# A change to a kernel

A Trainium2 kernel in raw Bass for eight cores. Each change is traced through the code before it is run; then its result is given, and at the end why.

## The inputs

From the reference program:

~~~python
D_MODEL = 1024
BATCH = 8
SEQ = 4096
DEPTH = 1
MEM_LEN = 256
EPS = 1e-6
LRU_WIDTH = D_MODEL
LRU_HEADS = 8
LRU_HEAD_DIM = LRU_WIDTH // LRU_HEADS
CONV_WIDTH = 4
LRU_C = 8.0
GLA_HEADS = 4
GLA_DV = D_MODEL // 8
GLA_DK = GLA_DV // 2
GLA_V_WIDTH = GLA_HEADS * GLA_DV
GLA_K_WIDTH = GLA_HEADS * GLA_DK
GLA_RANK = 16
GLA_TAU = 16.0
GLA_CHUNK = 64
XA_HEADS = 4
XA_HEAD_DIM = D_MODEL // 8
XA_WIDTH = XA_HEADS * XA_HEAD_DIM
MIX_WIDTH = LRU_WIDTH + GLA_V_WIDTH + XA_WIDTH
IN_SIZES = (LRU_WIDTH, GLA_K_WIDTH, GLA_K_WIDTH, GLA_V_WIDTH, GLA_RANK, XA_WIDTH, MIX_WIDTH)
IN_WIDTH = LRU_WIDTH + 2 * GLA_K_WIDTH + GLA_V_WIDTH + GLA_RANK + XA_WIDTH + MIX_WIDTH
def setup_inputs(seed: int = 0) -> dict:
    key = jax.random.key(seed)
    ks = jax.random.split(key, 20)
    f32 = jnp.float32
    nrm = lambda k, shape, scale: jax.random.normal(k, shape, f32) * scale
    x = jax.random.normal(ks[0], (BATCH, SEQ, D_MODEL), f32)
    mem = jax.random.normal(ks[1], (BATCH, MEM_LEN, D_MODEL), f32)
    norm_g = 1.0 + nrm(ks[2], (DEPTH, D_MODEL), 0.02)
    mem_norm_g = 1.0 + nrm(ks[3], (DEPTH, D_MODEL), 0.02)
    w_in = nrm(ks[4], (DEPTH, D_MODEL, IN_WIDTH), D_MODEL ** -0.5)
    conv_w = nrm(ks[5], (DEPTH, CONV_WIDTH, LRU_WIDTH), CONV_WIDTH ** -0.5)
    conv_b = nrm(ks[6], (DEPTH, LRU_WIDTH), 0.02)
    lru_w_a = nrm(ks[7], (DEPTH, LRU_HEADS, LRU_HEAD_DIM, LRU_HEAD_DIM), LRU_HEAD_DIM ** -0.5)
    lru_b_a = nrm(ks[8], (DEPTH, LRU_HEADS, LRU_HEAD_DIM), 0.02)
    lru_w_i = nrm(ks[9], (DEPTH, LRU_HEADS, LRU_HEAD_DIM, LRU_HEAD_DIM), LRU_HEAD_DIM ** -0.5)
    lru_b_i = nrm(ks[10], (DEPTH, LRU_HEADS, LRU_HEAD_DIM), 0.02)
    a_c = jax.random.uniform(ks[11], (DEPTH, LRU_WIDTH), f32, 0.9, 0.999)
    a0 = a_c ** (1.0 / LRU_C)
    lru_lambda = jnp.log(a0) - jnp.log1p(-a0)
    gla_w_g2 = nrm(ks[12], (DEPTH, GLA_RANK, GLA_K_WIDTH), GLA_RANK ** -0.5)
    gla_b_g = nrm(ks[13], (DEPTH, GLA_K_WIDTH), 0.02)
    gla_norm_g = 1.0 + nrm(ks[14], (DEPTH, GLA_V_WIDTH), 0.02)
    w_mem_kv = nrm(ks[15], (DEPTH, D_MODEL, 2 * XA_WIDTH), D_MODEL ** -0.5)
    w_out = nrm(ks[16], (DEPTH, MIX_WIDTH, D_MODEL), MIX_WIDTH ** -0.5)
    final_norm_g = 1.0 + nrm(ks[17], (D_MODEL,), 0.02)
    return {"x": x, "mem": mem, "norm_g": norm_g, "mem_norm_g": mem_norm_g, "w_in": w_in,
            "conv_w": conv_w, "conv_b": conv_b, "lru_w_a": lru_w_a, "lru_b_a": lru_b_a,
            "lru_w_i": lru_w_i, "lru_b_i": lru_b_i, "lru_lambda": lru_lambda,
            "gla_w_g2": gla_w_g2, "gla_b_g": gla_b_g, "gla_norm_g": gla_norm_g,
            "w_mem_kv": w_mem_kv, "w_out": w_out, "final_norm_g": final_norm_g}
~~~

## The kernel

This version passes the check below. Parts that the changes do not touch are left out, as marked.

~~~python
import contextlib
import numpy as np
import concourse.bass as bass
import concourse.mybir as mybir
from concourse.bass_utils import run_bass_kernel_spmd
F32 = mybir.dt.float32
BF16 = mybir.dt.bfloat16
AF = mybir.ActivationFunctionType
ALU = mybir.AluOpType
D = 1024
SEQ = 4096
NB = 8
MEM = 256
# ... lines 14 to 16 left out
O_LRU, O_Q, O_K, O_V, O_GLR, O_XQ, O_GATE = 0, 1024, 1280, 1536, 2048, 2064, 2576
NPV = 96
PV_CONVW, PV_CONVB, PV_BA, PV_BI, PV_LAM, PV_NG, PV_MNG, PV_GNG = 0, 32, 40, 48, 56, 64, 72, 80
C_ID, C_L, C_RST, NCC = 0, 128, 256, 384
T = 256
NSUB = T // 128
HALF = INW // 2
BIG, SMALL, OB, TB = (0, 1, 2, 3), (4, 5), (6,), (7,)
def build(S):
    NT = S // T
# ... lines 27 to 41 left out
    with contextlib.ExitStack() as es:
        def sb(name, shape, dtype=F32):
            return es.enter_context(nc.sbuf_tensor(name, shape, dtype))
        def sem(name):
            return es.enter_context(nc.semaphore(name))
        W1 = sb("W1", [128, 8, INW], BF16)
        W2 = sb("W2", [128, 16, D], BF16)
        WA = sb("WA", [128, 8, 128], BF16)
        WI = sb("WI", [128, 8, 128], BF16)
# ... lines 51 to 56 left out
        PV = sb("PV", [128, NPV])
        DP = sb("DP", [128, 36])
        WG = sb("WG", [17, 256])
        GLR = sb("GLR", [17, T])
# ... lines 61 to 67 stand in the diff
        PB = [es.enter_context(nc.psum_tensor("pb%d" % i, [128, 512], F32)) for i in range(7)]
        PTB = es.enter_context(nc.psum_tensor("ptb", [128, 1024], BF16))
        with contextlib.ExitStack() as ses:
            def ssb(name, shape, dtype=F32):
                return ses.enter_context(nc.sbuf_tensor(name, shape, dtype))
            STG = [ssb("stg%d" % i, [128, INW]) for i in range(2)]
            WKV = ssb("WKV", [128, 8, D], BF16)
            MEMT = ssb("MEMT", [128, 8, MEM], BF16)
# ... lines 76 to 79 left out
            CST = ssb("CST", [128, NCC])
        XL = [sb("xl%d" % i, [128, D]) for i in range(3)]
        HB = sb("HB", [128, D], BF16)
        HT = [sb("ht%d" % i, [128, 8, T], BF16) for i in range(2)]
# ... lines 84 to 92 stand in the diff
        Liu = sb("Liu", [128, 8, T], BF16)
        Z1 = sb("Z1", [128, 512])
        CUM = sb("CUM", [128, 512])
        QD = sb("QD", [128, 2, T], BF16)
        KD = sb("KD", [128, 2, T], BF16)
# ... lines 98 to 102 left out
        FD = sb("FD", [128, 2, 2])
        OS = sb("OS", [128, 24])
        QX = sb("QX", [128, 4, T], BF16)
        PR = sb("PR", [128, 4, MEM], BF16)
# ... lines 107 to 109 left out
        RS = sb("RS", [128, 8])
        full = [sem("bank_full%d" % i) for i in range(8)]
        free = [sem("bank_free%d" % i) for i in range(8)]
        ld_pv, ld_cst, ld_fgb, ld_wg, ld_mx = sem("ld_pv"), sem("ld_cst"), sem("ld_fgb"), sem("ld_wg"), sem("ld_mx")
        ld_stg = [sem("ld_stg%d" % i) for i in range(2)]
        d_const, a_lam, a_lam2, d_cv, a_cv = sem("d_const"), sem("a_lam"), sem("a_lam2"), sem("d_cv"), sem("a_cv")
        p_init = sem("p_init")
        a_msq, a_mln, a_mrs, a_mhb = sem("a_msq"), sem("a_mln"), sem("a_mrs"), sem("a_mhb")
# ... lines 118 to 124 stand in the diff
        a_f, a_eq, a_ek, d_sbf = sem("a_f"), sem("a_eq"), sem("a_ek"), sem("d_sbf")
        a_gsq, d_os, p_ov, p_or = sem("a_gsq"), sem("d_os"), sem("p_ov"), sem("p_or")
        d_mx, d_rc, d_nrm = sem("d_mx"), sem("d_rc"), sem("d_nrm")
        d_add, d_fin = sem("d_add"), sem("d_fin")
# ... lines 129 to 137 left out
        def filled(key):
            b, n = slot[key]
            return full[b], n
        def released(key):
            b, n = slot[key]
            return free[b], n
# ... lines 144 to 162 left out
        def pv(col):
            return PV[:, col:col + 1]
# ... lines 165 to 176 left out
        def pe_program(e):
# ... lines 178 to 187 left out
            def pair(key, t, col):
                b = begin(key, BIG)
                inproj(b, 0, col, t, False)
                inproj(b, T, col + 128, t, True)
            def tok(key, t, j, col):
                b = begin(key, BIG)
                for dc in range(8):
# ... lines 195 to 200 stand in the diff
            def xq(t, hp):
                pair(("xq", t, hp), t, O_XQ + 256 * hp)
            def glr(t):
                b = begin(("glr", t), BIG)
                inproj(b, 0, O_GLR, t, True, 16)
            def logits(t):
                b = begin(("G", t), BIG)
                e.wait_ge(*released(("glr", t)))
                for kc in range(2):
                    m = e.matmul(out=PB[b][:, kc * T:(kc + 1) * T], lhsT=WG[:, kc * 128:(kc + 1) * 128], rhs=GLR[:, :], start=True, stop=True)
# ... lines 211 to 219 stand in the diff
                for hh in range(2):
                    h = 2 * hp + hh
                    m = e.matmul(out=PB[b][:, hh * MEM:(hh + 1) * MEM], lhsT=QX[:, h, j * 128:(j + 1) * 128], rhs=KT[:, h, :], start=True, stop=True)
                m.then_inc(full[b], 1)
            def ptr(t, j):
                b = begin(("pt", t, j), TB)
                e.wait_ge(d_nrm, NSUB * t + j + 1)
                for i in range(8):
                    m = e.transpose(out=PTB[:, i * 128:(i + 1) * 128], in_=PR[:, i // 2, (i % 2) * 128:(i % 2 + 1) * 128], identity=IDB[:, :])
                m.then_inc(full[b], 1)
            def pvals(t, hp):
# ... lines 231 to 237 left out
            def ktr(t):
# ... lines 239 to 245 left out
            def att(t):
# ... lines 247 to 258 left out
            def gla_o(t, j):
                n = NSUB * t + j
                b = begin(("o", t, j), OB)
                e.wait_ge(*released(("te", t)))
                e.wait_ge(*released(("to", t)))
                e.wait_ge(*released(("v", t, j)))
                if n:
# ... lines 266 to 273 stand in the diff
                e.wait_ge(*released(("kt", t)))
                for h in range(4):
                    kc, hh = h // 2, h % 2
                    m = e.matmul(out=PB[b][hh * 64:(hh + 1) * 64, kc * 128:(kc + 1) * 128], lhsT=KTK[:, j, h * 64:(h + 1) * 64], rhs=VT[j][:, h * 128:(h + 1) * 128], start=True, stop=True)
                m.then_inc(full[b], 1)
            def ytr(t, j):
                b = begin(("yt", t, j), TB)
                e.wait_ge(*released(("o", t, j)))
                for h in range(4):
                    m = e.transpose(out=PTB[:, h * 128:(h + 1) * 128], in_=YG[:, h * 128:(h + 1) * 128], identity=IDB[:, :])
                m.then_inc(full[b], 1)
            def tr(t, j):
# ... lines 286 to 312 left out
            for h in range(4):
                b = begin(("mk", h), BIG)
                for dc in range(8):
                    m = e.matmul(out=PB[b][:, 0:MEM], lhsT=WKV[:, dc, h * 128:(h + 1) * 128], rhs=MEMT[:, dc, :], start=(dc == 0), stop=(dc == 7))
                m.then_inc(full[b], 1)
            for mc in range(2):
                b = begin(("mv", mc), SMALL)
                for dc in range(8):
                    m = e.matmul(out=PB[b][:, :], lhsT=MEMT[:, dc, mc * 128:(mc + 1) * 128], rhs=WKV[:, dc, 512:1024], start=(dc == 0), stop=(dc == 7))
                m.then_inc(full[b], 1)
            e.wait_ge(p_init, 1)
# ... lines 324 to 390 stand in the diff
                i = xbuf[key, t, j]
                if key == "A":
                    e.wait_ge(*x_loaded((key, t, j)))
                else:
                    e.wait_ge(*released(("out", t, j, 1)))
                prev = xuser[i - 1] if i else None
                if prev and prev[0] == "A":
                    e.wait_ge(*filled(("tr", prev[1], prev[2])))
# ... lines 399 to 406 left out
            def sg(t, p):
                b, n = slot["g", t, p]
                e.wait_ge(full[b], n)
                sg_slots_free(e, t)
                e.activation(out=SG[:, 2 * p:2 * p + 2, :], in_=two(PB[b][:, :]), func=AF.Tanh, scale=0.5).then_inc(a_sg, 1)
            def sgt(t, j):
                b, n = slot["gt", t, j]
                e.wait_ge(full[b], n)
                if t:
                    e.wait_ge(*released(("o", t - 1, j)))
                e.activation(out=SGT[j][:, :], in_=PB[b][:, :], func=AF.Tanh, scale=0.5).then_inc(a_sgt, 1)
            def u_copy(t, p):
                b, n = slot["u", t, p]
                e.wait_ge(full[b], n)
                k = 4 * t + p
                if k >= 2:
# ... lines 423 to 428 stand in the diff
                e.wait_ge(full[b], n)
                if t:
                    e.wait_ge(d_scan, n0 - 7)
                e.activation(out=La[:, c, :], in_=PB[b][:, 0:T], func=AF.Tanh, scale=0.5, bias=dp(c)).then_inc(a_tr, 1)
                if n0 >= 2:
                    e.wait_ge(d_liu, n0 - 1)
                e.activation(out=Lti[c % 2][:, :], in_=PB[b][:, T:2 * T], func=AF.Tanh, scale=0.5, bias=dp(8 + c)).then_inc(free[b], 1)
                e.wait_ge(a_tr, n0 + 1)
                e.activation(out=La[:, c, :], in_=La[:, c, :], func=AF.Exp, scale=dp(16 + c), bias=dp(16 + c)).then_inc(a_la, 1)
            def lru_sq(t, half):
                hs = slice(4 * half, 4 * half + 4)
                e.wait_ge(a_la, 8 * t + 4 * half + 4)
# ... lines 441 to 444 left out
            def lru_ln(t, half):
                hs = slice(4 * half, 4 * half + 4)
                e.wait_ge(a_lsq, 2 * t + half + 1)
                e.activation(out=Lm[:, hs, :], in_=Lm[:, hs, :], func=AF.Ln, scale=-0.25, bias=0.25).then_inc(a_ln, 1)
            def lru_root(t, half):
                hs = slice(4 * half, 4 * half + 4)
                e.wait_ge(a_ln, 2 * t + half + 1)
                e.activation(out=Lm[:, hs, :], in_=Lm[:, hs, :], func=AF.Exp, scale=0.5).then_inc(a_ms, 1)
            def qx(t, hp):
                b, n = slot["xq", t, hp]
                e.wait_ge(full[b], n)
                e.activation(out=QX[:, 2 * hp:2 * hp + 2, :], in_=two(PB[b][:, :]), func=AF.Copy).then_inc(free[b], 1)
            def ex(t, j, hp):
# ... lines 458 to 465 left out
            def pt_copy(t, j):
                b, n = slot["pt", t, j]
                e.wait_ge(full[b], n)
                e.activation(out=PT[:, :, j * 128:(j + 1) * 128], in_=PTB[:, :].rearrange("p (c t) -> p c t", c=8), func=AF.Copy).then_inc(free[b], 1)
            def v_copy(t, j):
                b, n = slot["v", t, j]
                e.wait_ge(full[b], n)
                e.activation(out=VT[j][:, :], in_=PB[b][:, :], func=AF.Copy).then_inc(free[b], 1)
            def glr_copy(t):
                b, n = slot["glr", t]
                e.wait_ge(full[b], n)
                e.activation(out=GLR[0:16, :], in_=PB[b][0:16, 0:T], func=AF.Copy).then_inc(free[b], 1)
            def z_exp(t):
                e.wait_ge(d_zc, t + 1)
                e.activation(out=Z1[:, :], in_=Z1[:, :], func=AF.Exp, scale=-1.0).then_inc(a_ze, 1)
            def z_ln(t):
                e.wait_ge(a_ze, t + 1)
                e.activation(out=Z1[:, :], in_=Z1[:, :], func=AF.Ln, bias=1.0).then_inc(a_zl, 1)
            def decays(t):
# ... lines 485 to 491 left out
            def kt_copy(t):
                b, n = slot["kt", t]
                e.wait_ge(full[b], n)
                e.activation(out=KTK[:, :, :], in_=two(PTB[:, 0:512]), func=AF.Copy).then_inc(free[b], 1)
            def gla_sq(t, j):
# ... lines 497 to 502 left out
            def yt_copy(t, j):
                b, n = slot["yt", t, j]
                e.wait_ge(full[b], n)
                sg_slots_free(e, t)
                e.activation(out=SG[:, 8:12, j * 128:(j + 1) * 128], in_=four(PTB[:, 0:512]), func=AF.Copy).then_inc(free[b], 1)
# ... lines 508 to 529 left out
            for mc in range(2):
# ... lines 531 to 539 left out
                e.activation(out=MHB[:, :], in_=MX[:, :], func=AF.Copy, scale=SM[:, 4 + mc:5 + mc]).then_inc(a_mhb, 1)
            for h in range(4):
                b, n = slot["mk", h]
                e.wait_ge(full[b], n)
                e.activation(out=KT[:, h, :], in_=PB[b][:, 0:MEM], func=AF.Copy, scale=128.0 ** -0.5).then_inc(free[b], 1)
            e.wait_ge(*released(("mv", 1)))
            e.wait_ge(*released(("mk", 3)))
            for j in range(NSUB):
# ... lines 548 to 618 stand in the diff
                e.wait_ge(a_sg, gate_no(t, p))
                e.scalar_tensor_tensor(out=SG[:, 2 * p:2 * p + 2, :], in0=SG[:, 2 * p:2 * p + 2, :], scalar=1.0, in1=two(PB[b][:, :]), op0=ALU.add, op1=ALU.mult).then_inc(free[b], 1)
            def sgt(t, j):
                b, n = slot["gt", t, j]
                e.wait_ge(a_sgt, NSUB * t + j + 1)
                e.scalar_tensor_tensor(out=SGT[j][:, :], in0=SGT[j][:, :], scalar=1.0, in1=PB[b][:, :], op0=ALU.add, op1=ALU.mult).then_inc(free[b], 1)
            def conv(t, p):
                k = 4 * t + p
                for i in range(2):
# ... lines 628 to 646 stand in the diff
                e.wait_ge(d_liu, 8 * t + 4 * half + 4)
                e.tensor_tensor(out=Lm[:, hs, :], in0=Lm[:, hs, :], in1=Liu[:, hs, :], op=ALU.mult).then_inc(d_mul, 1)
            def scan(t, c):
                e.wait_ge(d_mul, 2 * t + c // 4 + 1)
                if t:
                    e.wait_ge(d_hst, t)
                e.tensor_tensor_scan(out=Lm[:, c, :], data0=La[:, c, :], data1=Lm[:, c, :], initial=HST[:, c:c + 1], op0=ALU.mult, op1=ALU.add).then_inc(d_scan, 1)
            def hst(t):
                e.wait_ge(d_scan, 8 * (t + 1))
                e.tensor_copy(out=HST[:, :], in_=Lm[:, :, T - 1]).then_inc(d_hst, 1)
            def gla_clamp(t):
                b, n = slot["G", t]
                e.wait_ge(full[b], n)
                if t:
                    e.wait_ge(*released(("k", t - 1)))
                e.tensor_scalar(out=Z1[:, :], in0=PB[b][:, :], scalar1=-60.0, scalar2=None, op0=ALU.max).then_inc(d_zc, 1)
            def gla_logsig(t):
                b, n = slot["G", t]
                e.wait_ge(a_zl, t + 1)
                e.scalar_tensor_tensor(out=Z1[:, :], in0=Z1[:, :], scalar=-1.0, in1=PB[b][:, :], op0=ALU.mult, op1=ALU.min).then_inc(free[b], 1)
            def gla_cum(t):
# ... lines 668 to 685 left out
            def gla_qk(t):
# ... lines 687 to 695 left out
                e.tensor_tensor(out=KD[:, :, :], in0=two(PB[b][:, :]), in1=two(Z1[:, :]), op=ALU.mult).then_inc(free[b], 1)
            def mask(t):
                for hh, key in enumerate(("te", "to")):
                    b, n = slot[key, t]
                    e.wait_ge(full[b], n)
                    e.tensor_tensor(out=ATM[hh][:, :, :], in0=four(PB[b][:, :]), in1=MASK[:, :].rearrange("p (o t) -> p o t", o=1).broadcast_to([128, 4, 128]), op=ALU.mult).then_inc(free[b], 1)
            def sbf(t, j):
                n = NSUB * t + j
                e.wait_ge(a_f, t + 1)
                if n == 0:
# ... lines 706 to 715 stand in the diff
                if NSUB * t + j:
                    e.wait_ge(d_sbf, NSUB * t + j)
                for kc in range(2):
                    m = e.scalar_tensor_tensor(out=U[:, kc, :], in0=U[:, kc, :], scalar=FD[:, kc, j:j + 1], in1=PB[b][:, kc * 128:(kc + 1) * 128], op0=ALU.mult, op1=ALU.add)
                m.then_inc(free[b], 1)
            def gla_sum(t, j):
                e.wait_ge(a_gsq, NSUB * t + j + 1)
                e.tensor_reduce(out=OS[:, 4 * j:4 * j + 4], in_=four(YG[:, :]), axis=mybir.AxisListType.X, op=ALU.add).then_inc(d_os, 1)
            def gla_y(t, j):
                b, n = slot["o", t, j]
                e.wait_ge(p_or, NSUB * t + j + 1)
                e.wait_ge(*released(("gt", t, j)))
                for h in range(4):
                    hs = slice(h * 128, (h + 1) * 128)
                    m = e.scalar_tensor_tensor(out=YG[:, hs], in0=PB[b][:, hs], scalar=OS[:, 16 + 4 * j + h:17 + 4 * j + h], in1=SGT[j][:, hs], op0=ALU.mult, op1=ALU.mult)
                m.then_inc(free[b], 1)
            def mx(t, j, hp):
                b, n = slot["sc", t, j, hp]
                e.wait_ge(full[b], n)
                e.tensor_reduce(out=NM[:, 4 * j + 2 * hp:4 * j + 2 * hp + 2], in_=two(PB[b][:, :]), axis=mybir.AxisListType.X, op=ALU.max, negate=True).then_inc(d_mx, 1)
            def nrm(t, j):
                m = NSUB * t + j
                e.wait_ge(*released(("sc", t, j, 0)))
# ... lines 739 to 747 stand in the diff
                e.wait_ge(*released(("g", t, 6 + hp)))
                ys = slice(12 + 2 * hp, 14 + 2 * hp)
                e.tensor_tensor(out=SG[:, ys, :], in0=two(PB[b][:, :]), in1=SG[:, ys, :], op=ALU.mult).then_inc(free[b], 1)
            def xnorm(t, j):
# ... lines 752 to 757 stand in the diff
                i = xbuf["O", t, j]
                e.wait_ge(*x_loaded(("O", t, j)))
                for nh in range(2):
                    b, n = slot["out", t, j, nh]
                    e.wait_ge(full[b], n)
                    e.tensor_tensor(out=XL[i % 3][:, nh * 512:(nh + 1) * 512], in0=XL[i % 3][:, nh * 512:(nh + 1) * 512], in1=PB[b][:, :], op=ALU.add).then_inc(free[b], 1)
            def final(t, j):
                i = xbuf["O", t, j]
# ... lines 766 to 768 left out
                e.scalar_tensor_tensor(out=XL[i % 3][:, :], in0=XL[i % 3][:, :], scalar=SS[:, 4 * k + 2:4 * k + 3], in1=FGB[:, :], op0=ALU.mult, op1=ALU.mult).then_inc(d_fin, 1)
# ... lines 770 to 795 left out
            for g in range(2):
                e.wait_ge(ld_stg[g], 16 * (9 if g == 0 else 7))
                for c in (0, 2):
                    dc = 4 * g + c
                    e.tensor_scalar(out=WKV[:, dc, :], in0=STG[g][:, c * 1024:(c + 1) * 1024], scalar1=pv(PV_MNG + dc), scalar2=None, op0=ALU.mult).then_inc(d_cv, 1)
# ... lines 801 to 805 left out
            for mc in range(2):
                b, n = slot["mv", mc]
                e.wait_ge(full[b], n)
                e.tensor_copy(out=VM[:, mc, :], in_=PB[b][:, :]).then_inc(free[b], 1)
# ... lines 810 to 889 stand in the diff
                k0 = 12 * k
                lr = LUr[k % 2]
                cs = (2 * p, 2 * p + 1)
                if k >= 2:
                    e.wait_ge(d_u, 2 * (k - 1))
                if t:
                    e.wait_ge(p_cs, k0 - 36)
                e.tensor_copy(out=lr[:, :, 0:3], in_=UH[:, 2 * p:2 * p + 2, :]).then_inc(p_cs, 1)
                e.wait_ge(*released(("u", t, p)))
# ... lines 899 to 917 stand in the diff
                k = r % 8
                e.wait_ge(a_sq, r + 1)
                e.tensor_scalar(out=SS[:, 4 * k + 1:4 * k + 2], in0=SS[:, 4 * k:4 * k + 1], scalar1=1.0 / D, scalar2=EPS, op0=ALU.mult, op1=ALU.add).then_inc(p_var, 1)
                e.wait_ge(p_var, r + 1)
                e.tensor_tensor(out=SS[:, 4 * k + 2:4 * k + 3], in0=SS[:, 4 * k + 1:4 * k + 2], in1=NEGH[:, 0:1], op=ALU.pow).then_inc(p_rs, 1)
            def gla_rstd(t, j):
                n = NSUB * t + j
                e.wait_ge(d_os, n + 1)
                e.tensor_scalar(out=OS[:, 8 + 4 * j:12 + 4 * j], in0=OS[:, 4 * j:4 * j + 4], scalar1=1.0 / 128, scalar2=EPS, op0=ALU.mult, op1=ALU.add).then_inc(p_ov, 1)
                e.wait_ge(p_ov, n + 1)
                e.tensor_tensor(out=OS[:, 16 + 4 * j:20 + 4 * j], in0=OS[:, 8 + 4 * j:12 + 4 * j], in1=NEGH[:, :], op=ALU.pow).then_inc(p_or, 1)
            def lru_y(t, p):
                e.wait_ge(d_scan, 8 * t + 2 * p + 2)
                e.wait_ge(*released(("g", t, p)))
                ys = slice(2 * p, 2 * p + 2)
                e.tensor_tensor(out=SG[:, ys, :], in0=Lm[:, ys, :], in1=SG[:, ys, :], op=ALU.mult).then_inc(y_lru, 1)
            e.memset(UH[:, :, :], 0.0)
            e.memset(HST[:, :], 0.0)
            e.memset(U[:, :, :], 0.0)
            e.memset(SBF[:, :, :], 0.0)
            e.memset(CLP[0][:, :], 0.0)
            e.memset(GLR[:, :], 1.0)
            e.memset(NEGH[:, :], -0.5).then_inc(p_init, 1)
            e.wait_ge(*released(("mv", 1)))
            e.wait_ge(*released(("mk", 3)))
# ... lines 943 to 972 stand in the diff
                if i >= 3:
                    kind, t, j = xuser[i - 3]
                    if kind == "A":
                        e.wait_ge(d_hb, NSUB * t + j + 1)
                    else:
                        e.wait_ge(*x_stored(xuser[i - 3]))
                t0 = key[1] * T + key[2] * 128
# ... lines 980 to 1057 left out
def host_layout(inp, b, S):
    f = lambda a: np.ascontiguousarray(np.asarray(a, dtype=np.float32))
    chunked = lambda v: f(v).reshape(-1, 128).T
    pv = np.zeros((128, NPV), np.float32)
# ... lines 1062 to 1091 left out
~~~

## The check

Each version is built for the chip and then run in the instruction-level simulator with its race detector on. The run must end, and the outputs must be finite and agree with the reference within bounds. A version can fail by a data race, a semaphore race, a deadlock, NaN or inf, wrong values, a read of memory that it has not written, or a refusal by the build. The simulator fills memory that was never written with NaN and refuses most reads of bytes that still belong to an earlier tile.

## Change 1, to the kernel above

~~~diff
--- before.py
+++ after.py
@@ -61,7 +61,7 @@
         UH = sb("UH", [128, 8, 3])
         HST = sb("HST", [128, 8])
         U = sb("U", [128, 2, 128])
-        SBF = sb("SBF", [128, 4, 128], BF16)
+        SBF = sb("SBF", [128, 2, 128], BF16)
         SS = sb("SS", [128, 32])
         NEGH = sb("NEGH", [128, 4])
         CLP = [sb("clp%d" % i, [128, 2]) for i in range(2)]
@@ -84,9 +84,9 @@
         SG = sb("SG", [128, 16, T], BF16)
         SGT = [sb("sgt%d" % i, [128, 512], BF16) for i in range(NSUB)]
         LUr = [sb("lur%d" % i, [128, 2, T + 3]) for i in range(2)]
-        Lu = [sb("lu%d" % i, [128, T]) for i in range(4)]
+        Lu = sb("Lu", [128, 4, T])
         LT = [sb("lt%d" % i, [128, T]) for i in range(2)]
-        Lub = [sb("lub%d" % i, [128, T], BF16) for i in range(2)]
+        Lub = sb("Lub", [128, 2, T], BF16)
         La = sb("La", [128, 8, T])
         Lm = sb("Lm", [128, 8, T])
         Lti = [sb("lti%d" % i, [128, T]) for i in range(2)]
@@ -118,7 +118,7 @@
         ld_x = [sem("ld_x%d" % i) for i in range(3)]
         st_o = [sem("st_o%d" % i) for i in range(3)]
         a_sq, p_var, p_rs, d_hb = sem("a_sq"), sem("p_var"), sem("p_rs"), sem("d_hb")
-        p_cs, d_u, d_ub, d_liu, d_mul, d_scan, d_hst = sem("p_cs"), sem("d_u"), sem("d_ub"), sem("d_liu"), sem("d_mul"), sem("d_scan"), sem("d_hst")
+        p_cs, d_u, a_ub, d_liu, d_mul, d_scan, d_hst = sem("p_cs"), sem("d_u"), sem("a_ub"), sem("d_liu"), sem("d_mul"), sem("d_scan"), sem("d_hst")
         a_tr, a_la, a_lsq, a_ln, a_ms = sem("a_tr"), sem("a_la"), sem("a_lsq"), sem("a_ln"), sem("a_ms")
         y_lru, a_sg, a_sgt = sem("y_lru"), sem("a_sg"), sem("a_sgt")
         d_zc, a_ze, a_zl, d_cum, d_sub, d_fx = sem("d_zc"), sem("a_ze"), sem("a_zl"), sem("d_cum"), sem("d_sub"), sem("d_fx")
@@ -195,6 +195,9 @@
                     m = e.matmul(out=PB[b][:, :], lhsT=HT[t % 2][:, dc, j * 128:(j + 1) * 128], rhs=W1[:, dc, col:col + 512], start=(dc == 0), stop=(dc == 7))
                 m.then_inc(full[b], 1)
             def u(t, p):
+                if p == 0:
+                    for j in range(NSUB):
+                        e.wait_ge(*released(("tr", t, j)))
                 pair(("u", t, p), t, O_LRU + 256 * p)
             def gate(t, p):
                 pair(("g", t, p), t, O_GATE + 256 * p)
@@ -211,9 +214,9 @@
                 m.then_inc(full[b], 1)
             def lg(t, c):
                 b = begin(("lg", t, c), SMALL)
-                e.wait_ge(d_ub, 8 * t + c + 1)
-                e.matmul(out=PB[b][:, 0:T], lhsT=WA[:, c, :], rhs=Lub[c % 2][:, :], start=True, stop=True)
-                e.matmul(out=PB[b][:, T:2 * T], lhsT=WI[:, c, :], rhs=Lub[c % 2][:, :], start=True, stop=True).then_inc(full[b], 1)
+                e.wait_ge(a_ub, 4 * t + c // 2 + 1)
+                e.matmul(out=PB[b][:, 0:T], lhsT=WA[:, c, :], rhs=Lub[:, c % 2, :], start=True, stop=True)
+                e.matmul(out=PB[b][:, T:2 * T], lhsT=WI[:, c, :], rhs=Lub[:, c % 2, :], start=True, stop=True).then_inc(full[b], 1)
             def scores(t, j, hp):
                 b = begin(("sc", t, j, hp), SMALL)
                 e.wait_ge(*released(("xq", t, hp)))
@@ -266,8 +269,9 @@
                     e.wait_ge(d_sbf, n)
                 for h in range(4):
                     osl = slice(h * 128, (h + 1) * 128)
+                    hs = slice((h % 2) * 64, (h % 2 + 1) * 64)
                     e.matmul(out=PB[b][:, osl], lhsT=ATM[h % 2][:, 2 * j + h // 2, :], rhs=VT[j][:, osl], start=True, stop=False)
-                    m = e.matmul(out=PB[b][:, osl], lhsT=QD[:, h // 2, j * 128:(j + 1) * 128], rhs=SBF[:, h, :], start=False, stop=True)
+                    m = e.matmul(out=PB[b][:, osl], lhsT=QD[hs, h // 2, j * 128:(j + 1) * 128], rhs=SBF[hs, h // 2, :], start=False, stop=True)
                 m.then_inc(full[b], 1)
             def gla_kv(t, j):
                 b = begin(("kv", t, j), SMALL)
@@ -324,67 +328,68 @@
             e.wait_ge(ld_wg, 16)
             for j in range(NSUB):
                 tr(0, j)
-            for t in range(NT):
-                for j in range(NSUB):
-                    e.wait_ge(*released(("tr", t, j)))
-                u(t, 0)
-                u(t, 1)
-                glr(t)
-                u(t, 2)
-                logits(t)
-                u(t, 3)
-                xq(t, 0)
-                xq(t, 1)
-                tok(("v", t, 0), t, 0, O_V)
-                tok(("v", t, 1), t, 1, O_V)
-                lg(t, 0)
-                lg(t, 1)
-                scores(t, 0, 0)
-                scores(t, 0, 1)
-                tok(("gt", t, 0), t, 0, O_GATE + 1024)
-                pair(("q", t), t, O_Q)
-                pair(("k", t), t, O_K)
-                lg(t, 2)
-                lg(t, 3)
-                tok(("gt", t, 1), t, 1, O_GATE + 1024)
-                ptr(t, 0)
-                ktr(t)
-                att(t)
+            for t in range(NT + 1):
+                if t < NT:
+                    u(t, 0)
+                    u(t, 1)
+                    glr(t)
+                    u(t, 2)
+                    logits(t)
+                    u(t, 3)
+                    xq(t, 0)
+                    xq(t, 1)
+                    tok(("v", t, 0), t, 0, O_V)
+                    tok(("v", t, 1), t, 1, O_V)
+                    lg(t, 0)
+                    lg(t, 1)
+                    scores(t, 0, 0)
+                    scores(t, 0, 1)
+                    tok(("gt", t, 0), t, 0, O_GATE + 1024)
+                    pair(("q", t), t, O_Q)
+                    pair(("k", t), t, O_K)
+                    lg(t, 2)
+                    lg(t, 3)
+                    tok(("gt", t, 1), t, 1, O_GATE + 1024)
+                    ptr(t, 0)
+                    ktr(t)
+                    att(t)
                 if t:
                     out(t - 1, 0, 0)
-                scores(t, 1, 0)
-                scores(t, 1, 1)
-                gla_o(t, 0)
-                gla_kv(t, 0)
-                lg(t, 4)
+                if t < NT:
+                    scores(t, 1, 0)
+                    scores(t, 1, 1)
+                    gla_o(t, 0)
+                    gla_kv(t, 0)
+                    lg(t, 4)
                 if t:
                     out(t - 1, 0, 1)
                     out(t - 1, 1, 0)
-                ptr(t, 1)
-                lg(t, 5)
+                if t < NT:
+                    ptr(t, 1)
+                    lg(t, 5)
                 if t:
                     out(t - 1, 1, 1)
-                ytr(t, 0)
-                gla_o(t, 1)
-                gla_kv(t, 1)
-                gate(t, 6)
-                lg(t, 6)
-                gate(t, 7)
-                lg(t, 7)
-                pvals(t, 0)
-                pvals(t, 1)
-                gate(t, 0)
-                ytr(t, 1)
+                if t < NT:
+                    ytr(t, 0)
+                    gla_o(t, 1)
+                    gla_kv(t, 1)
+                    gate(t, 6)
+                    lg(t, 6)
+                    gate(t, 7)
+                    lg(t, 7)
+                    pvals(t, 0)
+                    pvals(t, 1)
+                    gate(t, 0)
+                    ytr(t, 1)
                 if t + 1 < NT:
                     tr(t + 1, 0)
-                gate(t, 1)
-                gate(t, 2)
+                if t < NT:
+                    gate(t, 1)
+                    gate(t, 2)
                 if t + 1 < NT:
                     tr(t + 1, 1)
-                gate(t, 3)
-            for j in range(NSUB):
-                for nh in range(2):
-                    out(NT - 1, j, nh)
+                if t < NT:
+                    gate(t, 3)
         def act_program(e):
             def stats(key, t, j):
                 r = rms[key, t, j]
@@ -423,6 +428,13 @@
                     e.wait_ge(d_u, 2 * (k - 1))
                     e.wait_ge(p_cs, 12 * (k - 1))
                 e.activation(out=LUr[k % 2][:, :, 3:3 + T], in_=two(PB[b][:, :]), func=AF.Copy).then_inc(free[b], 1)
+            def u_cast(t, p):
+                k = 4 * t + p
+                e.wait_ge(d_u, 2 * k + 2)
+                if k:
+                    e.wait_ge(*filled(("lg", (k - 1) // 4, 2 * ((k - 1) % 4) + 1)))
+                ps = slice(2 * (p % 2), 2 * (p % 2) + 2)
+                e.activation(out=Lub[:, :, :], in_=Lu[:, ps, :], func=AF.Copy).then_inc(a_ub, 1)
             def lru_act(t, c):
                 n0 = 8 * t + c
                 b, n = slot["lg", t, c]
@@ -548,71 +560,77 @@
                 stats("A", 0, j)
             for j in range(NSUB):
                 ht(0, j)
-            for t in range(NT):
-                u_copy(t, 0)
-                u_copy(t, 1)
-                glr_copy(t)
-                u_copy(t, 2)
-                z_exp(t)
-                z_ln(t)
+            for t in range(NT + 1):
+                if t < NT:
+                    u_copy(t, 0)
+                    u_copy(t, 1)
+                    glr_copy(t)
+                    u_copy(t, 2)
+                    z_exp(t)
+                    z_ln(t)
                 if t:
                     lru_ln(t - 1, 0)
                     lru_ln(t - 1, 1)
                     lru_root(t - 1, 0)
                     lru_root(t - 1, 1)
-                u_copy(t, 3)
-                qx(t, 0)
-                qx(t, 1)
-                decays(t)
-                v_copy(t, 0)
-                v_copy(t, 1)
-                lru_act(t, 0)
-                lru_act(t, 1)
-                ex(t, 0, 0)
-                ex(t, 0, 1)
-                sgt(t, 0)
-                lru_act(t, 2)
-                lru_act(t, 3)
-                lru_sq(t, 0)
-                sgt(t, 1)
-                pt_copy(t, 0)
-                kt_copy(t)
-                ex(t, 1, 0)
-                ex(t, 1, 1)
-                gla_sq(t, 0)
-                lru_act(t, 4)
-                pt_copy(t, 1)
-                lru_act(t, 5)
+                if t < NT:
+                    u_copy(t, 3)
+                    qx(t, 0)
+                    qx(t, 1)
+                    decays(t)
+                    u_cast(t, 0)
+                    v_copy(t, 0)
+                    v_copy(t, 1)
+                    lru_act(t, 0)
+                    lru_act(t, 1)
+                    u_cast(t, 1)
+                    ex(t, 0, 0)
+                    ex(t, 0, 1)
+                    sgt(t, 0)
+                    lru_act(t, 2)
+                    lru_act(t, 3)
+                    lru_sq(t, 0)
+                    sgt(t, 1)
+                    pt_copy(t, 0)
+                    kt_copy(t)
+                    u_cast(t, 2)
+                    ex(t, 1, 0)
+                    ex(t, 1, 1)
+                    gla_sq(t, 0)
+                    lru_act(t, 4)
+                    pt_copy(t, 1)
+                    lru_act(t, 5)
+                    u_cast(t, 3)
                 if t:
                     stats("O", t - 1, 0)
-                yt_copy(t, 0)
-                gla_sq(t, 1)
-                sg(t, 6)
-                lru_act(t, 6)
+                if t < NT:
+                    yt_copy(t, 0)
+                    gla_sq(t, 1)
+                    sg(t, 6)
+                    lru_act(t, 6)
                 if t:
                     stats("O", t - 1, 1)
-                sg(t, 7)
+                if t < NT:
+                    sg(t, 7)
                 if t + 1 < NT:
                     stats("A", t + 1, 0)
-                lru_act(t, 7)
-                lru_sq(t, 1)
-                sg(t, 0)
-                yt_copy(t, 1)
+                if t < NT:
+                    lru_act(t, 7)
+                    lru_sq(t, 1)
+                    sg(t, 0)
+                    yt_copy(t, 1)
                 if t + 1 < NT:
                     ht(t + 1, 0)
-                sg(t, 1)
+                if t < NT:
+                    sg(t, 1)
                 if t + 1 < NT:
                     stats("A", t + 1, 1)
-                sg(t, 2)
+                if t < NT:
+                    sg(t, 2)
                 if t + 1 < NT:
                     ht(t + 1, 1)
-                sg(t, 3)
-            lru_ln(NT - 1, 0)
-            lru_ln(NT - 1, 1)
-            lru_root(NT - 1, 0)
-            lru_root(NT - 1, 1)
-            for j in range(NSUB):
-                stats("O", NT - 1, j)
+                if t < NT:
+                    sg(t, 3)
         def dve_program(e):
             def sg(t, p):
                 b, n = slot["g", t, p]
@@ -628,19 +646,12 @@
                     c = 2 * p + i
                     n0 = 8 * t + c
                     e.wait_ge(p_cs, 12 * k + 10 + i)
-                    e.scalar_tensor_tensor(out=Lu[c % 4][:, :], in0=LUr[k % 2][:, i, 0:T], scalar=pv(PV_CONVW + c * 4), in1=Lu[c % 4][:, :], op0=ALU.mult, op1=ALU.add).then_inc(d_u, 1)
-                for i in range(2):
-                    c = 2 * p + i
-                    n0 = 8 * t + c
-                    e.wait_ge(d_u, n0 + 1)
-                    if n0 >= 2:
-                        e.wait_ge(*filled(("lg", (n0 - 2) // 8, (n0 - 2) % 8)))
-                    e.tensor_copy(out=Lub[c % 2][:, :], in_=Lu[c % 4][:, :]).then_inc(d_ub, 1)
+                    e.scalar_tensor_tensor(out=Lu[:, c % 4, :], in0=LUr[k % 2][:, i, 0:T], scalar=pv(PV_CONVW + c * 4), in1=Lu[:, c % 4, :], op0=ALU.mult, op1=ALU.add).then_inc(d_u, 1)
             def liu(t, c):
                 e.wait_ge(*released(("lg", t, c)))
                 if t:
                     e.wait_ge(d_mul, 2 * (t - 1) + c // 4 + 1)
-                e.scalar_tensor_tensor(out=Liu[:, c, :], in0=Lti[c % 2][:, :], scalar=1.0, in1=Lu[c % 4][:, :], op0=ALU.add, op1=ALU.mult).then_inc(d_liu, 1)
+                e.scalar_tensor_tensor(out=Liu[:, c, :], in0=Lti[c % 2][:, :], scalar=1.0, in1=Lu[:, c % 4, :], op0=ALU.add, op1=ALU.mult).then_inc(d_liu, 1)
             def mul(t, half):
                 hs = slice(4 * half, 4 * half + 4)
                 e.wait_ge(a_ms, 2 * t + half + 1)
@@ -706,10 +717,7 @@
                     return
                 e.wait_ge(*released(("kv", (n - 1) // NSUB, (n - 1) % NSUB)))
                 e.wait_ge(*filled(("o", (n - 1) // NSUB, (n - 1) % NSUB)))
-                for h in range(4):
-                    psl = slice((h % 2) * 64, (h % 2 + 1) * 64)
-                    m = e.tensor_scalar(out=SBF[psl, h, :], in0=U[psl, h // 2, :], scalar1=FD[psl, h // 2, j:j + 1], scalar2=None, op0=ALU.mult)
-                m.then_inc(d_sbf, 1)
+                e.tensor_tensor(out=SBF[:, :, :], in0=U[:, :, :], in1=FD[:, :, j:j + 1].broadcast_to([128, 2, 128]), op=ALU.mult).then_inc(d_sbf, 1)
             def state(t, j):
                 b, n = slot["kv", t, j]
                 e.wait_ge(full[b], n)
@@ -739,9 +747,7 @@
                 e.wait_ge(*released(("sc", t, j, 1)))
                 e.reciprocal(out=RS[:, 4 * j:4 * j + 4], in_=SE[:, 4 * j:4 * j + 4]).then_inc(d_rc, 1)
                 e.wait_ge(d_rc, m + 1)
-                for h in range(4):
-                    m = e.tensor_scalar(out=PR[:, h, :], in0=PR[:, h, :], scalar1=RS[:, 4 * j + h:4 * j + h + 1], scalar2=None, op0=ALU.mult)
-                m.then_inc(d_nrm, 1)
+                e.tensor_tensor(out=PR[:, :, :], in0=PR[:, :, :], in1=RS[:, 4 * j:4 * j + 4].rearrange("p (h o) -> p h o", o=1).broadcast_to([128, 4, MEM]), op=ALU.mult).then_inc(d_nrm, 1)
             def xy(t, hp):
                 b, n = slot["pv", t, hp]
                 e.wait_ge(full[b], n)
@@ -752,6 +758,8 @@
                 i = xbuf["A", t, j]
                 r = rms["A", t, j]
                 k = r % 8
+                if j:
+                    e.wait_ge(*filled(("tr", t, j - 1)))
                 e.wait_ge(p_rs, r + 1)
                 e.tensor_scalar(out=HB[:, :], in0=XL[i % 3][:, :], scalar1=SS[:, 4 * k + 2:4 * k + 3], scalar2=None, op0=ALU.mult).then_inc(d_hb, 1)
             def residual(t, j):
@@ -810,80 +818,80 @@
             e.wait_ge(ld_fgb, 16)
             e.wait_ge(p_init, 1)
             for j in range(NSUB):
-                if j:
-                    e.wait_ge(*filled(("tr", 0, j - 1)))
                 xnorm(0, j)
-            for t in range(NT):
-                gla_clamp(t)
-                conv(t, 0)
-                gla_logsig(t)
-                gla_cum(t)
-                conv(t, 1)
+            for t in range(NT + 1):
+                if t < NT:
+                    gla_clamp(t)
+                    conv(t, 0)
+                    gla_logsig(t)
+                    gla_cum(t)
+                    conv(t, 1)
                 if t:
                     mul(t - 1, 0)
-                    for c in range(4):
-                        scan(t - 1, c)
-                mx(t, 0, 0)
-                mx(t, 0, 1)
-                gla_qk(t)
-                liu(t, 0)
-                liu(t, 1)
+                    scan(t - 1, 0)
+                    scan(t - 1, 1)
+                    scan(t - 1, 2)
+                    scan(t - 1, 3)
+                if t < NT:
+                    mx(t, 0, 0)
+                    mx(t, 0, 1)
+                    gla_qk(t)
+                    liu(t, 0)
+                    liu(t, 1)
+                    nrm(t, 0)
                 if t:
                     mul(t - 1, 1)
-                    for c in range(4, 8):
-                        scan(t - 1, c)
+                    scan(t - 1, 4)
+                    scan(t - 1, 5)
+                    scan(t - 1, 6)
+                    scan(t - 1, 7)
                     hst(t - 1)
-                nrm(t, 0)
-                sgt(t, 0)
-                conv(t, 2)
-                mask(t)
-                sbf(t, 0)
-                liu(t, 2)
-                liu(t, 3)
-                sgt(t, 1)
-                mx(t, 1, 0)
-                mx(t, 1, 1)
-                state(t, 0)
-                sbf(t, 1)
-                nrm(t, 1)
-                gla_sum(t, 0)
-                liu(t, 4)
-                conv(t, 3)
+                if t < NT:
+                    sgt(t, 0)
+                    conv(t, 2)
+                    mask(t)
+                    sbf(t, 0)
+                    liu(t, 2)
+                    liu(t, 3)
+                    sgt(t, 1)
+                    mx(t, 1, 0)
+                    mx(t, 1, 1)
+                    state(t, 0)
+                    sbf(t, 1)
+                    nrm(t, 1)
+                    gla_sum(t, 0)
+                    liu(t, 4)
+                    conv(t, 3)
                 if t:
                     residual(t - 1, 0)
-                gla_y(t, 0)
-                liu(t, 5)
-                state(t, 1)
-                gla_sum(t, 1)
+                if t < NT:
+                    gla_y(t, 0)
+                    liu(t, 5)
+                    state(t, 1)
+                    gla_sum(t, 1)
                 if t:
                     final(t - 1, 0)
                     residual(t - 1, 1)
-                sg(t, 6)
-                liu(t, 6)
-                sg(t, 7)
-                xy(t, 0)
-                xy(t, 1)
-                gla_y(t, 1)
-                liu(t, 7)
+                if t < NT:
+                    sg(t, 6)
+                    liu(t, 6)
+                    sg(t, 7)
+                    xy(t, 0)
+                    xy(t, 1)
+                    gla_y(t, 1)
+                    liu(t, 7)
                 if t + 1 < NT:
                     xnorm(t + 1, 0)
                 if t:
                     final(t - 1, 1)
-                sg(t, 0)
-                sg(t, 1)
+                if t < NT:
+                    sg(t, 0)
+                    sg(t, 1)
                 if t + 1 < NT:
-                    e.wait_ge(*filled(("tr", t + 1, 0)))
                     xnorm(t + 1, 1)
-                sg(t, 2)
-                sg(t, 3)
-            for half in range(2):
-                mul(NT - 1, half)
-                for c in range(4 * half, 4 * half + 4):
-                    scan(NT - 1, c)
-            for j in range(NSUB):
-                residual(NT - 1, j)
-            for j in range(NSUB):
-                final(NT - 1, j)
+                if t < NT:
+                    sg(t, 2)
+                    sg(t, 3)
         def pool_program(e):
             def conv(t, p):
                 k = 4 * t + p
@@ -899,19 +907,19 @@
                 if 8 * t + 2 * p >= 4:
                     e.wait_ge(d_liu, 8 * t + 2 * p - 2)
                 for i, c in enumerate(cs):
-                    e.tensor_scalar(out=Lu[c % 4][:, :], in0=lr[:, i, 3:3 + T], scalar1=pv(PV_CONVW + c * 4 + 3), scalar2=pv(PV_CONVB + c), op0=ALU.mult, op1=ALU.add).then_inc(p_cs, 1)
+                    e.tensor_scalar(out=Lu[:, c % 4, :], in0=lr[:, i, 3:3 + T], scalar1=pv(PV_CONVW + c * 4 + 3), scalar2=pv(PV_CONVB + c), op0=ALU.mult, op1=ALU.add).then_inc(p_cs, 1)
                 e.wait_ge(p_cs, k0 + 1)
                 for i, c in enumerate(cs):
                     e.tensor_scalar(out=LT[i][:, :], in0=lr[:, i, 2:2 + T], scalar1=pv(PV_CONVW + c * 4 + 2), scalar2=0.0, op0=ALU.mult, op1=ALU.add).then_inc(p_cs, 1)
                 for i, c in enumerate(cs):
                     e.wait_ge(p_cs, k0 + 4 + i)
-                    e.tensor_tensor(out=Lu[c % 4][:, :], in0=Lu[c % 4][:, :], in1=LT[i][:, :], op=ALU.add).then_inc(p_cs, 1)
+                    e.tensor_tensor(out=Lu[:, c % 4, :], in0=Lu[:, c % 4, :], in1=LT[i][:, :], op=ALU.add).then_inc(p_cs, 1)
                 for i, c in enumerate(cs):
                     e.wait_ge(p_cs, k0 + 6 + i)
                     e.tensor_scalar(out=LT[i][:, :], in0=lr[:, i, 1:1 + T], scalar1=pv(PV_CONVW + c * 4 + 1), scalar2=0.0, op0=ALU.mult, op1=ALU.add).then_inc(p_cs, 1)
                 for i, c in enumerate(cs):
                     e.wait_ge(p_cs, k0 + 8 + i)
-                    e.tensor_tensor(out=Lu[c % 4][:, :], in0=Lu[c % 4][:, :], in1=LT[i][:, :], op=ALU.add).then_inc(p_cs, 1)
+                    e.tensor_tensor(out=Lu[:, c % 4, :], in0=Lu[:, c % 4, :], in1=LT[i][:, :], op=ALU.add).then_inc(p_cs, 1)
                 e.tensor_copy(out=UH[:, 2 * p:2 * p + 2, :], in_=lr[:, :, T:T + 3]).then_inc(p_cs, 1)
             def rstd(key, t, j):
                 r = rms[key, t, j]
@@ -943,30 +951,30 @@
             e.wait_ge(p_init, 1)
             for j in range(NSUB):
                 rstd("A", 0, j)
-            for t in range(NT):
-                conv(t, 0)
-                conv(t, 1)
+            for t in range(NT + 1):
+                if t < NT:
+                    conv(t, 0)
+                    conv(t, 1)
                 if t:
                     lru_y(t - 1, 0)
                     lru_y(t - 1, 1)
-                conv(t, 2)
+                if t < NT:
+                    conv(t, 2)
                 if t:
                     lru_y(t - 1, 2)
                     lru_y(t - 1, 3)
-                conv(t, 3)
-                gla_rstd(t, 0)
+                if t < NT:
+                    conv(t, 3)
+                    gla_rstd(t, 0)
                 if t:
                     rstd("O", t - 1, 0)
-                gla_rstd(t, 1)
+                if t < NT:
+                    gla_rstd(t, 1)
                 if t:
                     rstd("O", t - 1, 1)
                 if t + 1 < NT:
                     rstd("A", t + 1, 0)
                     rstd("A", t + 1, 1)
-            for p in range(4):
-                lru_y(NT - 1, p)
-            for j in range(NSUB):
-                rstd("O", NT - 1, j)
         def sp_program(e):
             def load_x(key):
                 i = xbuf[key]
~~~

### Trace

1. The hunks, in order.
 - `SBF` goes from `[128, 4, 128]` to `[128, 2, 128]`.
 - `Lu` (4 tensors) and `Lub` (2 tensors) each become one tensor with a slot index.
 - Semaphore `d_ub` becomes `a_ub`.
 - PE `u` takes in the `tr` waits for `p == 0`. `lg` waits on `a_ub`. `gla_o` uses 64-row slices of `QD` and `SBF`. The PE loop becomes `range(NT + 1)`.
 - ACT gains `u_cast`, and its loop is folded too.
 - DVE: `conv` loses the cast loop, `liu` is reindexed, `sbf` and `nrm` become one `tensor_tensor` each, and `xnorm` takes in a `tr` wait. The loop is folded, `nrm(t, 0)` moves ahead of `mul(t - 1, 1)`, and the tail gains `hst(NT-1)` and a new order of `final` and `residual`.
 - Pool: `Lu` is reindexed and the loop folded.

2. `SBF` contents. `gla_kv` puts head h = 2*kc + hh at partitions `hh * 64` and columns `kc * 128`, and `state` keeps that in `U[:, kc, :]`. So h=3 is rows 64..127 of `U[:, 1, :]`. The new `sbf` multiplies all of `U` by `FD[:, :, j:j+1]` broadcast along 128, which is the same per-row, per-kc factor as the old `FD[psl, h // 2, j:j + 1]`. `gla_o` reads `SBF[hs, h // 2, :]` with `QD[hs, h // 2, ...]`: for h=3, rows 64..127 and kc=1. The old product ran over 128 rows with the other half of `SBF` left at zero by the memset, so the sum is unchanged. For n=0 the memset still covers the whole tensor, and PE waits `p_init`.

3. Is the 64-row matmul legal, and is its accumulation sound? Both operands start at partition 0 or 64, which the Trainium skill's TensorE page lists among the allowed tile starts. Each head runs a full-K matmul with `start=True`, then the 64-row one with `start=False` on the same columns, and the group closes before the next head's first matmul clears the bank's bits. No other head still needs those bits.
 The PSUM page warns that writes from different row tiles into one bank × quadrant at the same time collide. Here h=0's lower tile and h=1's upper tile have h=1's full-array matmul between them, which occupies both row groups, and the TensorE page states that matmuls start and end in program order. The two half tiles are never adjacent.

4. `SBF` and `U` ordering. `sbf` at n waits released kv(n-1), which is the last `state` write, and filled o(n-1), the last `SBF` read. Its single instruction gives `d_sbf` = n. `gla_o` and `state` at n wait for n. For n=0 it returns and nobody waits. With n=1, `d_sbf` reaches 1 and both waits are met. The counts agree.

5. `nrm`. `RS[:, 4j:4j+4]` is viewed as `[128, 4, 1]` and broadcast to `[128, 4, 256]`, against `PR` in place. Head h gets `RS[4j+h]`, as before. `d_rc` at m+1 orders the reciprocal before the read, and `m` is still the integer there. Both inputs are in SBUF at partition 0, so no quadrant mismatch arises. `d_nrm` still gets one increment per call.

6. `u_cast` data. Pair p holds channels 2p and 2p+1, at slots c % 4 = 2*(p%2) and the next; `ps` is exactly those. For p=3 that is slots 2 and 3. The wait is `d_u` >= 2k+2: `conv` still increments twice per pair, so k=0 needs 2, and k=5 (t=1, p=1) needs 12. `lg` waits `a_ub` >= 4t + c//2 + 1: c=0 and c=1 at t=0 need 1, c=7 needs 4. Only ACT increments `a_ub`.

7. Can `u_cast` overwrite `Lub` while PE reads it? It waits filled lg((k-1)//4, 2*((k-1)%4)+1): k=1 waits lg(0,1), and k=4 waits lg(0,7). The full increment is on the second matmul of the odd channel, and matmuls complete in order, so both slots are finished.

8. Can Pool rewrite `Lu` before ACT has read it? Pool conv waits `d_liu` >= 8t+2p-2. For t=0, p=2 that is 2: liu 0 and 1 done. `liu` waits released lg(c), released by `lru_act`, which waited the lg matmul, which waited `a_ub`. The cast is therefore ordered ahead by that chain, which also gives `liu` its order behind `conv` on DVE now that the `d_u` wait in `conv` is gone.

9. Does the removed DVE wait on filled lg leave another buffer bare? `ATM` and `QD` reuse against gla_o(t-1,1) is ordered by state(t-1,1), which waits kv(t-1,1), a later PE matmul. `Liu` and `Lti` reuse keep their `d_mul` and `d_liu` waits. Nothing printed leaned on the removed one.

10. Deadlock through the casts, middle trip t.
 - u_cast(t,0) needs DVE conv(t,0) and lg(t-1,7); neither needs v_copy.
 - u_cast(t,1) needs conv(t,1), ahead of `mx` on DVE, and lg(t,1), which needs u_cast(t,0).
 - u_cast(t,2) needs conv(t,2) on DVE, behind nrm(t,0), the scans and sgt(t,0). ex(t,0,*) and ACT's sgt(t,0) are already issued. Pool conv(t,2) needs `d_liu` 8t+2, which is liu(t,1). lg(t,3) needs only u_cast(t,1) and the bank that ex(t,0,1) released.
 - u_cast(t,3) needs conv(t,3), behind nrm(t,1), gla_sum(t,0) and liu(t,4). Those want ex(t,1,*), gla_sq(t,0) and lru_act(t,4), all ahead of it on ACT. Pool needs liu(t,3) and lru_y(t-1,3).
 - PE's lg(t,6) follows.
 No cycle.

11. `nrm(t, 0)` earlier on DVE: it waits ex(t,0,*), behind lru_act(t,0) and (t,1), which want `d_scan` 8t-7 and 8t-6, scans 0 and 1 of t-1. Scans 0..3 are already ahead of it. lru_act(t,2) and (t,3) want 8t-5 and 8t-4, also ahead. lru_act(t,4) wants 8t-3, scan 4, which now follows `nrm`; ACT reaches that only later. The lines of `ex` and `lru_sq` that are partly left out cannot be read, but `ex` kept its place before `lru_sq`.

12. First and last trips. At t=0 every t-1 call is skipped. At t=NT only t-1 calls run: PE issues out(NT-1) in the same order as before. On DVE, hst(NT-1) waits `d_scan` 8*NT, which the eight scans give; its write to `HST` has no later reader. final(NT-1,0) now precedes residual(NT-1,1): it needs rstd("O",NT-1,0), hence stats("O",NT-1,0), which needs residual(NT-1,0) only through its printed wait. PE can issue all four `out` groups in four BIG banks. xnorm and `u` wait on the same `tr` keys at the same queue positions as before.

13. Setup overlay and space: `SBF` shrinks, the merged tensors keep their sizes, and ACT is past the mv and mk waits before its first `Lub` write. Nothing new is read unwritten.

14. No fault found. The riskiest access is the `Lub` write on ACT, closed by the filled lg(k-1) wait; next is the 64-row accumulation, closed by the full-array matmul between half tiles. The remaining doubt lies in partly unseen waits. Forecast: the version passes.

Verdict before the run: it passes the check (chance of passing: 88 in 100).

### Result

The version failed with a data race.

~~~text
PsumBankConflict: PSUM bank conflict (core 0): PE WRITE(pb6) and the earlier PE WRITE(pb6) both use PSUM bank 6, partitions 0-31, and nothing orders them: the earlier instruction is PE instruction #288 and engine PE is only synchronized with PE instructions through #282. PSUM collision: two Tensor Engine matmuls from different row tiles (stationary operands at SBUF partitions 0 and 64, tiling mode 64x128) write the same PSUM bank quadrant (partitions 0-127 and 0-127) without ordering. The PE array runs different row tiles of one tiling mode concurrently; on trn2 this is NRT error 1004 (PSUM_COLLISION) at 4 or more fp32 columns per matmul and silently wrong sums at 1-2 columns.
Prior Instruction I-392 :  PE Matmult out=[dt.float32@pb6_set:[[512, 128], [1, 128]]] in=[dt.bfloat16@SBF_set:[[256, 64], [1, 128]], dt.bfloat16@QD_set:[[512, 64], [1, 128]]] start_tensor_calc=False stop_tensor_calc=True tile_size=(64, 128) tile_position=(0, 0) 
Current Instruction I-394 :  PE Matmult out=[dt.float32@pb6_set+128:[[512, 128], [1, 128]]] in=[dt.bfloat16@SBF_set+16384:[[256, 64], [1, 128]], dt.bfloat16@QD_set+32768:[[512, 64], [1, 128]]] start_tensor_calc=False stop_tensor_calc=True tile_size=(64, 128) tile_position=(64, 0) 
~~~

## Trying a fix

The message names two writes of `pb6` in `gla_o`: I-392, h=0's product of 64-row `QD` and `SBF` slices at row tile (0, 0), and I-394, h=1's at (64, 0). Columns 0 and 128 share bank 6 and all its quadrants. PE is synchronized with itself only through #282, short of #288. Step 3 saw this hazard but took h=1's full-array matmul, between them in program order, as the barrier; queue order is no completion wait. The change's `hs` slices set this off; h=1/h=2 and h=2/h=3 repeat it. A repair must wait for the lower tile's completion before the upper tile starts. Taking heads 0, 2, 1, 3 needs one such wait and keeps the compact `SBF`; each head's accumulation group still closes before the next begins.

~~~diff
--- before.py
+++ after.py
@@ -127,4 +127,5 @@
         d_mx, d_rc, d_nrm = sem("d_mx"), sem("d_rc"), sem("d_nrm")
         d_add, d_fin = sem("d_add"), sem("d_fin")
+        e_oh = sem("e_oh")
         slot = {}
         uses = [0] * 8
@@ -268,9 +269,13 @@
                 if n:
                     e.wait_ge(d_sbf, n)
-                for h in range(4):
+                for h in (0, 2, 1, 3):
+                    if h == 1:
+                        e.wait_ge(e_oh, n + 1)
                     osl = slice(h * 128, (h + 1) * 128)
                     hs = slice((h % 2) * 64, (h % 2 + 1) * 64)
                     e.matmul(out=PB[b][:, osl], lhsT=ATM[h % 2][:, 2 * j + h // 2, :], rhs=VT[j][:, osl], start=True, stop=False)
                     m = e.matmul(out=PB[b][:, osl], lhsT=QD[hs, h // 2, j * 128:(j + 1) * 128], rhs=SBF[hs, h // 2, :], start=False, stop=True)
+                    if h == 2:
+                        m.then_inc(e_oh, 1)
                 m.then_inc(full[b], 1)
             def gla_kv(t, j):
~~~

Head 2's half matmul raises `e_oh` to n+1 before head 1 starts, so both lower tiles are complete. The bank's release through `gla_y` orders the upper tiles before the next call. The count is one per call and PE waits only for work it already issued, so no cycle arises; head 3 still raises `full`. The added semaphore takes no SBUF. The main risk is a later fault that the early stop hid, likely in partly unseen waits. Chance of passing: 86 in 100.

The patched version passed the check.

The run confirms that one completion wait between the lower and the upper row tiles satisfies the check, though the patched version was not run on a chip. It is a cure: head 1 starts only after head 2's half matmul has completed. It keeps the compact `SBF` and gives up the printed head order and any overlap across that wait. The wait also holds head 1's `ATM` matmul, although it could stand just before that head's half matmul. A wait is not the only possible repair, as the text before the run has it: row tiles that write different banks do not break the rule.

## Why change 1 failed

The deciding rule is in the Trainium skill's PSUM page: TensorE writes from different row tiles of one tiling mode into one bank × quadrant must be synchronized by software, and disjoint columns do not help. Before the change, `QD[:, h // 2, ...]` and `SBF[:, h, :]` spanned all 128 rows, so `gla_o` issued no row tiles.

The same page measures error 1004 for such row tiles at 4 or more columns; here each matmul writes 128. Whether the full-array matmul between them keeps these two apart on a chip was not tried.

The trace in hindsight. Step 3 went wrong. It cited the collision rule, then closed it with "h=1's full-array matmul between them, which occupies both row groups, and the TensorE page states that matmuls start and end in program order."

That an intervening full-array matmul orders two row tiles was assumed. The same TensorE page shows row tiles starting about 4 ns apart and overlapping, and the PSUM page leaves synchronization to software. The failing `gla_o` has no wait inside `for h in range(4)`, and `b` is one bank for all four heads. Those lines, with `hs` starting at 0 and 64, showed the unordered pair before the run. Step 14 repeats the unsupported closing.

Step 3's claim that the half tiles "are never adjacent" is true of issue order within the loop but does not answer the rule. Step 2's arithmetic holds: the 64-row product drops only rows that were zero.

To carry over. When a change cuts matmul operands to partition slices that make different row tiles, such as those starting at 0 and 64 here, check whether the tiles write the same PSUM bank and quadrant with nothing that waits for the first to complete; disjoint columns, or a full-array matmul issued in between, did not count as ordering here.
